# A change to a kernel

A Trainium2 kernel in Tile. Each change is traced through the code before it is run; then its result is given, and at the end why.

## The inputs

From the reference program:

~~~python
D_MODEL = 1024
BATCH = 1
SEQ = 1024
DEPTH = 1
HEAD_DIM = 64
D_MIX = D_MODEL
GDN_HEADS = (D_MIX // 2) // HEAD_DIM
GDN_WIDTH = GDN_HEADS * HEAD_DIM
SWA_Q_HEADS = (D_MIX - GDN_WIDTH) // HEAD_DIM
SWA_KV_HEADS = 2
SWA_GROUP = SWA_Q_HEADS // SWA_KV_HEADS
SWA_WIDTH = SWA_Q_HEADS * HEAD_DIM
SWA_KV_WIDTH = SWA_KV_HEADS * HEAD_DIM
WINDOW = 128
CONV_WIDTH = 4
CHUNK = 64
D_FF = ((8 * D_MODEL // 3 + 255) // 256) * 256
PROJ_WIDTH = 4 * GDN_WIDTH + 2 * GDN_HEADS + SWA_WIDTH + 2 * SWA_KV_WIDTH
EPS = 1e-6
kernel_name = 'hymba_gdn_swa_adaln'
_drawn_inputs = setup_inputs
def setup_inputs(seed: int = 0) -> dict:
    key = jax.random.key(seed)
    ks = jax.random.split(key, 20)
    f32 = jnp.float32
    nrm = lambda k, shape, scale: jax.random.normal(k, shape, f32) * scale
    gain = lambda k, shape: 1.0 + 0.1 * jax.random.normal(k, shape, f32)
    a_init = jax.random.uniform(ks[6], (DEPTH, GDN_HEADS), f32, 1.0, 16.0)
    dt = jnp.exp(jax.random.uniform(ks[7], (DEPTH, GDN_HEADS), f32, np.log(1e-3), np.log(1e-1)))
    return {
        'x': nrm(ks[0], (BATCH, SEQ, D_MODEL), 1.0),
        'c': nrm(ks[1], (BATCH, D_MODEL), 1.0),
        'w_ada': nrm(ks[2], (DEPTH, D_MODEL, 6 * D_MODEL), D_MODEL ** -0.5),
        'b_ada': nrm(ks[3], (DEPTH, 6 * D_MODEL), 0.1),
        'norm1_w': gain(ks[4], (DEPTH, D_MODEL)),
        'w_in': nrm(ks[5], (DEPTH, D_MODEL, PROJ_WIDTH), D_MODEL ** -0.5),
        'conv_w': nrm(ks[8], (DEPTH, CONV_WIDTH, 1, 3 * GDN_WIDTH), CONV_WIDTH ** -0.5),
        'a_log': jnp.log(a_init),
        'dt_bias': dt + jnp.log(-jnp.expm1(-dt)),
        'gdn_norm_w': gain(ks[9], (DEPTH, HEAD_DIM)),
        'q_norm_w': gain(ks[10], (DEPTH, HEAD_DIM)),
        'k_norm_w': gain(ks[11], (DEPTH, HEAD_DIM)),
        'sinks': nrm(ks[12], (DEPTH, SWA_Q_HEADS), 1.0),
        'w_out': nrm(ks[13], (DEPTH, D_MIX, D_MODEL), D_MIX ** -0.5),
        'norm2_w': gain(ks[14], (DEPTH, D_MODEL)),
        'w_gate': nrm(ks[15], (DEPTH, D_MODEL, D_FF), D_MODEL ** -0.5),
        'w_up': nrm(ks[16], (DEPTH, D_MODEL, D_FF), D_MODEL ** -0.5),
        'w_down': nrm(ks[17], (DEPTH, D_FF, D_MODEL), D_FF ** -0.5),
    }
def setup_inputs(seed=0):
    import zlib
    import numpy as np
    out = dict(_drawn_inputs(seed))
    spreads = {}
    factors = {'q_norm_w': 5.361, 'k_norm_w': 5.981, 'sinks': 26.984}
    for name, (base, spread) in spreads.items():
        noise = np.random.default_rng([zlib.crc32(name.encode()), seed]).standard_normal(out[name].shape)
        drawn = base * np.exp(spread * noise) if base else spread * noise
        out[name] = __import__('jax').numpy.asarray(drawn.astype(out[name].dtype))
    for name, factor in factors.items():
        out[name] = (out[name] * factor).astype(out[name].dtype)
    return out
~~~

## The kernel

This version passes the check below. Parts that the changes do not touch are left out, as marked.

~~~python
from contextlib import ExitStack
import concourse.bass as bass
import concourse.tile as tile
from concourse import mybir
from concourse.masks import make_identity
from concourse._compat import with_exitstack
F32 = mybir.dt.float32
F32R = mybir.dt.float32r
BF16 = mybir.dt.bfloat16
I32 = mybir.dt.int32
AF = mybir.ActivationFunctionType
ALU = mybir.AluOpType
AX = mybir.AxisListType
PSUM = bass.MemoryType.PSUM
P = 128
T = 1024
TH = 512
D = 1024
KT = D // P
H = 8
HD = 64
# ... lines 22 to 32 stand in the diff
LOADS = ((), (2,), (3,), (), (4,), (), (), (5,))
JOIN = (0, 0, 1, 2, 3)
POOL_AT = (("w2",), ("m3", "w3"), ("m4",), ("m5", "m6", "k0", "k1"), ("k2", "k3"), (), (), ())
POOL_AT = tuple(tuple((s[0], int(s[1])) for s in a) for a in POOL_AT)
PRELUDE = ((0, 'm'), (6, 'm'), (6, 'q2'), (2, 'm'))
GATE_HOOKS = 16
Q3_HOOKS = (0, 5)
GATE_FILL = 5
SWA_FROM = 10
SWA_HOOKS = 36
SWA_PIECES = 80
OUT_FROM = 29
EPS = 1e-6
NEG = -1.0e30
SMALL = 123
NSK = 272
@with_exitstack
def tile_hybrid_layer(
    ctx: ExitStack,
    tc: tile.TileContext,
    xT: bass.AP,
    small: bass.AP,
    rowvec: bass.AP,
    ada: bass.AP,
    ada2: bass.AP,
    wmain: bass.AP,
    wskv: bass.AP,
    wout: bass.AP,
    wgate: bass.AP,
    wup: bass.AP,
    wdown: bass.AP,
    yT: bass.AP,
):
    nc = tc.nc
    pe, dve, act, pool, sp = nc.tensor, nc.vector, nc.scalar, nc.gpsimd, nc.sync
    cp = ctx.enter_context(tc.tile_pool(name="cp", bufs=1))
    px = ctx.enter_context(tc.tile_pool(name="px", bufs=6))
    stacks = {"left": [], "right": []}
    def open_pool(name, bufs, side="left"):
        stacks[side].append(tc.alloc_tile_pool(name=name, bufs=bufs, side=side, reuse_waits="tile"))
        return stacks[side][-1]
    def close_pools(n, side="left"):
        for _ in range(n):
            stacks[side].pop().release()
    p16 = open_pool("p16", 4)
    p8 = open_pool("p8", 4)
    wp = open_pool("wp", 2)
    p4 = open_pool("p4", 2, "right")
    psp = ctx.enter_context(tc.tile_pool(name="psp", bufs=1, space=PSUM))
    psd = [tc.alloc_tile_pool(name="psd0", bufs=2, space=PSUM, reuse_waits="tile")]
    def new_banks():
        psd[0].release()
        psd[0] = tc.alloc_tile_pool(name=f"psd{len(psd)}", bufs=2, space=PSUM, reuse_waits="tile")
        psd.append(None)
    P_BUFS = {"q0": 1, "q1": 1, "qq": 2}
    def t4(name, shape=(P, T), tag=None, dt=F32):
        if tag is None:
            return px.tile(list(shape), dt, tag="s4", name=name)
        return (px if tag == "e" else p4).tile(list(shape), dt, tag="s4" + tag, name=name, bufs=2)
    def t2(name):
        return cp.tile([P, TH], F32, tag="scr", name=name, bufs=3)
    def bank(tag, name):
        if tag in ("u", "sw"):
            return psd[0].tile([P, TH], F32, tag=tag, name=name)
        return psp.tile([P, TH], F32, tag=tag, name=name, bufs=P_BUFS[tag])
    cnt = {"warm": 0, "sm": 0, "dense": 0, "all": 0}
    def sm(name, q=None):
        if q is None:
            q = cnt["sm"] % 4
            cnt["sm"] += 1
        return bank(("q0", "q1", "qq", "qq")[q], name)
    def dbank(name, tags=("u", "sw"), key="dense"):
        t = tags[cnt[key] % len(tags)]
        cnt[key] += 1
        return bank(t, name)
    def r(ap):
        return ap.bitcast(F32R)
    def bc(ap, shape):
        return ap.broadcast_to(list(shape))
    def half(hf):
# ... lines 113 to 123 left out
    pool.affine_select(out=tribd, in_=onesbd, compare_op=ALU.is_ge, fill=0.0, base=0,
# ... lines 125 to 127 left out
    for lo in (0, 64):
        pool.affine_select(out=cmask[lo:lo + 64], in_=cmask[lo:lo + 64], compare_op=ALU.is_ge,
                           fill=NEG, base=0, pattern=[[1, HD]], channel_multiplier=-1)
    xt, done = {}, {}
    def load_x(hf):
        for k in range(KT):
            if k % 2 == 0:
                xt[k // 2, hf] = t4(f"xt{k}_{hf}", (P, 2, TH), tag="abad"[2 * hf + k // 4])
# ... lines 136 to 167 left out
    def split(hi, lo, src, eng):
        act.activation(out=r(hi), in_=src, func=AF.Copy)
        last = eng.tensor_tensor(out=r(lo), in0=src, in1=hi, op=ALU.subtract)
        if eng is pool:
            done["pool"] = last
    def wunit(src, name, kt=KT, eng=None, parts=None, raw=None, steps=1):
        if parts is None:
            w = wp.tile([P, 2, KT, P], F32, tag="w", name=name)
            parts = w[:, 0], w[:, 1]
        if raw is None:
            raw = wp.tile([P, KT, P], F32, tag="wr", name=name + "r")
        sp.dma_start(out=raw[:, 0:kt], in_=src)
        for i in range(steps):
            ks_ = slice(i * kt // steps, (i + 1) * kt // steps)
            split(parts[0][:, ks_], parts[1][:, ks_], raw[:, ks_], eng or pool)
        return parts
    def mm3(out, lhs, rhs, first, last):
        pe.matmul(out, lhsT=r(lhs[0]), rhs=r(rhs[0]), start=first, stop=False)
# ... lines 186 to 194 left out
    def run(gen):
        for _ in gen:
            pass
# ... lines 198 to 204 left out
    for i in range(KT):
        pe.transpose(out=ps_c[i // 4][:, i % 4 * P:(i % 4 + 1) * P], in_=bc(c_col[:, i:i + 1], (P, P)), identity=ident)
# ... lines 207 to 212 left out
    def mod_col(u, eng=dve, bias=True):
        w = adat.pop(u)
        if eng is dve:
# ... lines 216 to 233 left out
    def ada_gen(u0, q=None):
        ps = sm(f"ps_ada{u0}", q)
        for m in range(2):
            for n in (2 * m, 2 * m + 1):
                w = adat.pop(u0 + n)
                for k in range(KT):
                    g = k % 4
                    pe.matmul(ps[32 * g:32 * g + 32, n * P:(n + 1) * P], lhsT=bc(c_col[:, k:k + 1], (P, 32)), rhs=w[:, k],
# ... lines 242 to 256 left out
    def rstd_row(rs, name, q=None):
        pr = sm(f"rowps_{name}", q)
        for i in range(4):
            pe.transpose(out=pr[:, i * P:(i + 1) * P], in_=bc(rs[:, i:i + 1], (P, P)), identity=ident)
# ... lines 261 to 267 left out
    def keep_warm(n):
        ps = sm(f"warm{cnt['warm']}", 3)
        cnt["warm"] += 1
        for _ in range(n):
            pe.transpose(out=ps[:, 0:P], in_=ident, identity=ident)
    def norm1_gen(hf, q):
        sq = {}
        for k in range(KT):
            if k in (0, 2):
                pair = t4(f"sq{k}_{hf}", (P, 2, TH))
            sq[k] = pair[:, k % 2] if k < 4 else t2(f"sq{k}_{hf}")
# ... lines 279 to 292 left out
    def modulate(hi, lo, out, x, row, a, sh, eng):
        if eng is dve:
# ... lines 295 to 305 left out
    ktok, vs, abt = None, None, cp.tile([P, NB, 16], F32, name="abt")
# ... lines 307 to 316 left out
    wides, CT = {}, {"gq": 0, "gk": 4, "gv": 8}
# ... lines 318 to 341 left out
    def query_evac(p, hf, ps):
        if hf == 0:
            kq[p] = p8.tile([P, NB, 256], F32, tag="s8", name=f"kq{p}")
        qt = t2(f"qt{p}_{hf}")
# ... lines 346 to 354 left out
    def gate_evac(p, hf, ps):
        z = t2(f"z{p}_{hf}")
# ... lines 357 to 363 left out
    BASE = {"gk": 0, "gq": 4, "gv": 8, "gz": 12, "sq": 16}
    EVAC = {"gk": key_evac, "gq": query_evac, "gv": value_evac, "gz": gate_evac, "sq": wquery_evac}
    def two_units(kinds, tags, wide=False):
        if wide:
            for kind, p in kinds:
                wides[CT[kind] + p] = psd[0].tile([P, 2, TH], F32, tag="w", name=f"ps_{kind}{p}")
        w = [wunit(wmain[BASE[kind] + p], f"w_{kind}{p}") for kind, p in kinds]
        for hf in range(2):
            for i, (kind, p) in enumerate(kinds):
                yield from proj(kind, p, (hf,), w[i], tags)
    def proj(kind, p, halves=(0, 1), w=None, tags=("u", "sw")):
        if w is None:
            w = wunit(wmain[BASE[kind] + p], f"w_{kind}{p}_{halves[0]}")
        for hf in halves:
            ps = wides[CT[kind] + p][:, hf] if CT.get(kind, 99) + p in wides else dbank(f"ps_{kind}{p}_{hf}", tags)
            yield from unit(ps, w, h_hl(hf))
            EVAC[kind](p, hf, ps)
            yield
    ATAG = ("ee", "cc", "dd", "ee", "cc", "dd", "ee", "cc")
    START = (("gk", 0), ("gk", 1), ("gq", 0), ("gq", 1))
# ... lines 384 to 390 left out
    def load_pair(k):
        for u, tag in zip((k, k + 8), ATAG[k]):
# ... lines 393 to 408 left out
        w_raw[u] = wp.tile([P, KT, P], F32, tag="wr", name=f"w_s{u}r")
# ... lines 410 to 453 left out
    for a, b, c in zip(halves(wg[0][0]), halves(wg[0][1]), halves(w_raw[0])):
# ... lines 455 to 460 left out
    ps_u = [bank(t, f"ps_{kind}{p}_0") for t, (kind, p) in zip(("u", "sw", "u", "sw"), START)]
# ... lines 462 to 492 left out
    for k in range(KT + 1):
# ... lines 494 to 507 left out
        else:
            start_lo(k - 1)
            n1 = norm1_gen(1, 3)
            next(n1)
            ktok = t4("ktok", (P, NB, P))
            vs = t4("vs", (P, NB, P))
# ... lines 514 to 525 left out
    next(n1)
    with tc.issue_after(done["x"].ins):
        w_2 = [wunit(wmain[2], "w_gk2", parts=[t4(f"w_gk2{x}", (P, KT, P), tag="e") for x in "hl"]), wunit(wmain[6], "w_gq2")]
# ... lines 529 to 531 left out
    def skv_unit(i):
        ps = dbank(f"ps_skv{i}")
        for k in range(KT):
            skv_mm(ps, i, k)
            if k < KT - 1:
                yield
        skv_out(ps, i)
        yield
    for u in (0, 1):
        EVAC[START[u][0]](START[u][1], 0, ps_u[u])
    first = skv_unit(3)
    for _ in range(START_FILL):
        next(first)
    next(n1)
# ... lines 546 to 552 left out
    def chain(*gens):
        for g in gens:
            yield from g
    def tok(name):
        return cp.tile([P, H, NB], F32, name=name)
# ... lines 558 to 563 left out
    def token_gen():
        tsc = t4("tsc", (P, 16, H, NB), tag="a")
# ... lines 566 to 568 left out
        dve.tensor_tensor(out=xa, in0=abt[:, :, 0:8].rearrange("p b h -> p h b"),
                          in1=bc(dtb_r.unsqueeze(2), (P, H, NB)), op=ALU.add)
# ... lines 571 to 588 left out
        dve.scalar_tensor_tensor(out=gt, in0=lp, scalar=-1.0, in1=bc(ealog.unsqueeze(2), (P, H, NB)),
# ... lines 590 to 620 left out
    AQ = tc.dram_tile([H, NB, P, 2, HD], F32, name="AQ")
    KD = tc.dram_tile([NB, P, 512], F32, name="KD")
    BV = tc.dram_tile([NB, P, 512], F32, name="BV")
    KQ = tc.dram_tile([NB, P, 4, 256], F32, name="KQ")
    rnq = cp.tile([P, 4, 2, NB], F32, name="rnq")
    def tok_sumsq(src, out, name, q=(None, None), copy=None):
        for g in range(2):
# ... lines 628 to 634 left out
            if copy is not None:
                act.activation(out=copy[:, half(g)], in_=ps, func=AF.Copy)
    def scale_rows(x, src, name, q=(None, None)):
        wide = t4(f"wide_{name}", (P, NB, 2, HD), tag="d")
        srcb = bc(src.rearrange("p j b -> p b j").unsqueeze(3), (P, NB, 2, HD))
# ... lines 640 to 649 left out
    def pair_stats(p):
        kn = kns[p]
        ee = ees[p] = t4(f"ee{p}", (P, 2, NB, HD), tag="a")
# ... lines 653 to 656 left out
        pool.tensor_tensor(out=ee, in0=ee, in1=bc(gtok[:, 2 * p:2 * p + 2].unsqueeze(3), (P, 2, NB, HD)), op=ALU.subtract)
        eef = ee.rearrange("p j b c -> p (j b) c")
        dve.tensor_tensor(out=eef, in0=eef, in1=bc(cmask.unsqueeze(1), (P, 16, HD)), op=ALU.min)
        act.activation(out=ee, in_=ee, func=AF.Exp)
        st = cp.tile([P, 4, NB], F32, tag="st", name=f"st{p}", bufs=2)
        kd = t4(f"kd{p}", (P, NB, 2, HD), tag="b")
# ... lines 663 to 665 left out
        rn = cp.tile([P, 4, NB], F32, tag="rn", name=f"rn{p}", bufs=2)
# ... lines 667 to 669 left out
        fk = cp.tile([P, 2, NB], F32, tag="fk", name=f"fk{p}", bufs=2)
        dve.tensor_tensor(out=fk, in0=rn[:, 0:2], in1=ed[:, 2 * p:2 * p + 2], op=ALU.mult)
        pool.tensor_tensor(out=kd, in0=kd, in1=bc(fk.rearrange("p j b -> p b j").unsqueeze(3), (P, NB, 2, HD)), op=ALU.mult)
        done["kd"] = sp.dma_start(out=KD[:, :, p * P:(p + 1) * P].rearrange("b s x -> s b x"), in_=kd.rearrange("p b j d -> p b (j d)"))
        return rn
    def pair_rows(p, rn):
# ... lines 676 to 678 left out
        s8 = lambda ap: ap.rearrange("p (b s c) -> p b s c", b=NB, s=2)
        dve.tensor_tensor(out=kq[p].rearrange("p b (s c) -> p b s c", s=4)[:, :, 0:4:3], in0=s8(kn), in1=s8(nb_row),
                          op=ALU.mult)
    def pair_products(p):
        kn, kb, ee = kns.pop(p), kq.pop(p), ees.pop(p)
        for g in range(2):
            aq = t4(f"aq{p}{g}", (P, 2, 4, 2, HD), tag="c")
            for j in range(2):
# ... lines 687 to 695 left out
                dve.tensor_tensor(out=aq[:, j], in0=pv,
                                  in1=bc(ee[:, j, 4 * g:4 * g + 4].unsqueeze(2), (P, 4, 2, HD)), op=ALU.mult)
                sp.dma_start(out=AQ[2 * p + j, 4 * g:4 * g + 4].rearrange("b s x c -> s b (x c)"),
                             in_=aq[:, j].rearrange("p b x c -> p b (x c)"))
        eg_row = load_row(1, p, f"egrow{p}")
        kb8 = kb.rearrange("p b (s x c) -> p (b s) x c", s=2, x=2)
        eg8 = eg_row.rearrange("p (s c) -> p s c", c=HD).unsqueeze(2)
        pool.tensor_tensor(out=kb8, in0=kb8, in1=bc(eg8, (P, 16, 2, HD)), op=ALU.mult)
        sp.dma_start(out=KQ[:, :, p].rearrange("b s x -> s b x"), in_=kb)
    def pair_gen(p):
        rn = pair_stats(p)
        yield
        pair_rows(p, rn)
        yield
        pair_products(p)
        yield
    XT = tc.dram_tile([P, 2, 32, 32], F32, name="XT")
    XN = tc.dram_tile([P, 32, 32], F32, name="XN")
    def solve():
        lanes = [t4(f"lanes{g}", (P, 32, 32), tag="e") for g in range(2)]
        AQv = AQ.rearrange("h b (par g r) x c -> par g (h b) r x c", par=2, g=2)
        for g in range(2):
            for par in range(2):
                sp.dma_start(out=lanes[g][par * 64:par * 64 + 64], in_=AQv[par, g][:, :, par, g * 32:(g + 1) * 32])
        tmp = t2("soltmp")
        for i in range(1, 31):
            n = i * (31 - i)
            tv = [tmp[:, g * 256:g * 256 + n].rearrange("p (k r) -> p k r", k=i) for g in range(2)]
            for g, L in enumerate(lanes):
                dve.tensor_tensor(out=tv[g], in0=bc(L[:, i, i + 1:32].unsqueeze(1), (P, i, 31 - i)),
                                  in1=bc(L[:, 0:i, i:i + 1], (P, i, 31 - i)), op=ALU.mult)
            for g, L in enumerate(lanes):
                dve.tensor_tensor(out=L[:, 0:i, i + 1:32], in0=L[:, 0:i, i + 1:32], in1=tv[g], op=ALU.add)
        for g in range(2):
            dve.memset(lanes[g].rearrange("p a b -> p (a b)")[:, 0:1024:33], 1.0)
        xn_ = t4("xnat", (P, 32, 32), tag="a")
        dve.tensor_copy(out=xn_, in_=lanes[0].rearrange("p a b -> p b a"))
        for g in range(2):
            sp.dma_start(out=XT[:, g], in_=lanes[g])
        sp.dma_start(out=XN, in_=xn_)
    def value_gen(p):
        vt = vts.pop(p)
        bv = t4(f"bv{p}", (P, NB, 2, HD), tag="b")
        for g in range(2):
            pt = sm(f"pt_v{p}{g}")
            for i in range(4):
                b = 4 * g + i
                pe.transpose(out=pt[:, i * P:(i + 1) * P], in_=vt[:, b * P:(b + 1) * P], identity=ident)
            dve.tensor_tensor(out=bv[:, 4 * g:4 * g + 4], in0=pt.rearrange("p (b j d) -> p b j d", b=4, j=2),
                              in1=bc(beta[:, 2 * p:2 * p + 2, 4 * g:4 * g + 4].rearrange("p j b -> p b j").unsqueeze(3),
                                     (P, 4, 2, HD)), op=ALU.mult)
        sp.dma_start(out=BV[:, :, p * P:(p + 1) * P].rearrange("b s x -> s b x"), in_=bv.rearrange("p b j d -> p b (j d)"))
        yield
    wqk = cp.tile([P, 1], F32, name="wqk")
    dve.tensor_scalar(out=wqk, in0=qnw, scalar1=knw, scalar2=8.0, op0=ALU.mult, op1=ALU.mult)
    ks = []
    def key_gen():
        sqk = t4("sqk", (P, 16, HD), tag="c")
        kt3 = ktok.rearrange("p b (v d) -> p (b v) d", v=2)
        act.activation(out=sqk, in_=kt3, func=AF.Square)
        ssk = cp.tile([P, 16], F32, name="ssk")
        dve.tensor_reduce(out=ssk, in_=sqk, axis=AX.X, op=ALU.add)
        dve.tensor_scalar(out=ssk, in0=ssk, scalar1=HD * EPS, scalar2=None, op0=ALU.add)
        rnk = cp.tile([P, 16], F32, name="rnk")
        rsqrt(rnk, ssk, 16, "sk")
        rnk3 = rnk.rearrange("p (b v) -> p b v", v=2)
        for v in range(2):
            ks.append(p8.tile([P, 2, T], F32, tag="s8", name=f"ks{v}"))
            kdp = t4(f"kdp{v}", (P, NB, 2, HD), tag="c")
            for dup in range(2):
                pool.tensor_tensor(out=kdp[:, :, dup], in0=ktok[:, :, v * HD:(v + 1) * HD],
                                   in1=bc(rnk3[:, :, v:v + 1], (P, NB, HD)), op=ALU.mult)
            yield
            for g in range(2):
                ps = sm(f"ps_kd{v}{g}")
                for i in range(4):
                    b = 4 * g + i
                    pe.transpose(out=ps[:, i * P:(i + 1) * P],
                                 in_=kdp[:, b].rearrange("p u d -> p (u d)"), identity=ident)
                act.activation(out=r(ks[v][:, 0, half(g)]), in_=ps, func=AF.Copy, scale=wqk)
                dve.scalar_tensor_tensor(out=r(ks[v][:, 1, half(g)]), in0=ps, scalar=wqk, in1=ks[v][:, 0, half(g)],
                                         op0=ALU.mult, op1=ALU.subtract)
# ... lines 778 to 784 stand in the diff
    def fill(n):
        with tc.high_priority():
            for _ in range(n):
                next(dense, None)
    def val(p):
        run(value_gen(p))
# ... lines 791 to 807 stand in the diff
    def wquery_gen(p):
        q = qss.pop(p)
        st = cp.tile([P, 2, NB], F32, tag="stq", name=f"stq{p}", bufs=2)
        tok_sumsq(lambda b: q[:, b * P:(b + 1) * P], st, f"sq{p}", (2, 3))
        for j in range(2):
            dve.tensor_scalar(out=st[:, j], in0=st[:, j], scalar1=HD * EPS, scalar2=SLOPE(2 * p + j) ** 2,
                              op0=ALU.add, op1=ALU.mult)
        rn = cp.tile([P, 2, NB], F32, tag="rnq_", name=f"rnq{p}", bufs=2)
        rsqrt(rn.rearrange("p a b -> p (a b)"), st.rearrange("p a b -> p (a b)"), 16, f"s{p}")
        yield
        scale_rows(q, rn, f"s{p}", (2, 3))
        qh, ql = (t4(f"q{x}{p}", tag="d") for x in "hl")
        act.activation(out=r(qh), in_=q, func=AF.Copy)
        pool.tensor_tensor(out=r(ql), in0=q, in1=qh, op=ALU.subtract)
        pool.dma_start(out=QS[0, p], in_=r(qh))
        pool.dma_start(out=QS[1, p], in_=r(ql))
        yield
    SLOPE = lambda hh: 2.0 ** -(hh + 1)
    base = cp.tile([P, 256], F32, name="base")
    basei = t2("basei")[:, 0:256].bitcast(I32)
    pool.iota(basei, pattern=[[1, 256]], base=-P, channel_multiplier=-1)
    pool.tensor_copy(out=base, in_=basei)
    pool.affine_select(out=base, in_=base, compare_op=ALU.is_ge, fill=NEG, base=P, pattern=[[-1, 256]], channel_multiplier=1)
    pool.affine_select(out=base, in_=base, compare_op=ALU.is_gt, fill=NEG, base=0, pattern=[[1, 256]], channel_multiplier=-1)
    slopes = cp.tile([P, H], F32, name="slopes")
    for g in range(2):
        for n in range(4):
            pool.memset(slopes[:, 4 * g + n:4 * g + n + 1], SLOPE(4 * g + 2 * (n % 2) + n // 2))
    queries = [wquery_gen(p) for p in range(4)]
    q0, q1, q2, q3 = queries
    values = [value_gen(p) for p in range(4)]
    v0, v1, v2, v3 = values
    for n, visit in zip(VISITS_B, (v0, v1, v2, v3, q0, q0, q1, q1, q2)):
        fill(n)
        next(visit)
    dve.scalar_tensor_tensor(out=a2, in0=modc[:, 32:40], scalar=1.0, in1=n2w, op0=ALU.add, op1=ALU.mult)
    mixed = {}
    def mixed_tile(grp, hf):
        if (grp, hf) not in mixed:
            mixed[grp, hf] = p16.tile([P, 4, 2, TH], F32, tag="s16", name=f"mix{grp}_{hf}")
        return mixed[grp, hf]
    def put_mixed(grp, b, src, eng, blks=slice(0, 4)):
        m = mixed_tile(grp, b // 4)
        bs = slice((b % 4) * P, (b % 4) * P + P)
        split(m[:, blks, 0, bs], m[:, blks, 1, bs], src, eng)
    S = [cp.tile([P, 4, P], F32, name=f"S{i}") for i in range(2)]
    for s_ in S:
        pool.memset(s_, 0.0)
    XTv = XT.rearrange("(q h b) g r c -> q b g r h c", q=2, h=H)
    XNv = XN.rearrange("(q h b) r c -> q b r h c", q=2, h=H)
    rvt = t4("rvt", (P, 2, 512))
    txs = []
    for i in range(2):
        tx = t4(f"tx{i}", (P, H, P), tag="b")
        txs.append(tx)
        for par in range(2):
            pool.memset(tx[par * 64 + 32:par * 64 + 64, :, 0:32], 0.0)
    def merge(b):
        aqb = t4(f"aqb{b}", (P, H, 2, HD), tag="a")
        sp.dma_start(out=aqb, in_=AQ[:, b].rearrange("h p x c -> p h x c"))
        tx = txs[b % 2]
        for par in range(2):
            r0 = par * 64
            for g in range(2):
                sp.dma_start(out=tx[r0 + g * 32:r0 + g * 32 + 32, :, g * 32:g * 32 + 32], in_=XTv[par, b, g])
            sp.dma_start(out=tx[r0:r0 + 32, :, 64:96], in_=XNv[par, b])
        yield
        ps = sm(f"psm{b}", 2)
        for par in range(2):
            r0 = par * 64
            r1 = r0 + 32
            for h in range(H):
                pe.matmul(ps[r1:r1 + 32, h * 32:h * 32 + 32], lhsT=aqb[r0:r0 + 32, h, par, 32:64],
                          rhs=tx[r0:r0 + 32, h, 64:96], start=True, stop=True, tile_position=(r0, r1))
        for par in range(2):
            r1 = par * 64 + 32
            act.activation(out=tx[r1:r1 + 32, :, 96:128], in_=ps[r1:r1 + 32, 0:256].rearrange("p (h c) -> p h c", h=H),
                           func=AF.Copy)
        yield
        ps = sm(f"psn{b}", 2)
# ... lines 888 to 900 left out
    def scan_chunk(c):
# ... lines 902 to 912 left out
        on = zon[:, 1].rearrange("p a t -> p (a t)")
# ... lines 914 to 928 left out
        if c < 15:
# ... lines 930 to 935 left out
            for j in range(2):
                js = slice(j * 64, j * 64 + 64)
                pool.tensor_tensor(out=s1[js, :, js], in0=s0[js, :, js],
                                   in1=bc(decbc[js, :, c:c + 1], (64, 4, HD)), op=ALU.mult)
# ... lines 940 to 945 left out
    def scan_out(b):
        zon, po = blk.pop(b)[2:4]
        z, on = zon[:, 0], zon[:, 1].rearrange("p a t -> p (a t)")
# ... lines 949 to 962 left out
        pool.tensor_tensor(out=on3, in0=on3, in1=bc(fo.unsqueeze(2), (P, H, HD)), op=ALU.mult)
# ... lines 964 to 1001 left out
    def swa_e(b, g, s, st, nk):
# ... lines 1003 to 1015 left out
        pool.tensor_tensor(out=s[:, 0:2, 0:nk], in0=s[:, 0:2, 0:nk], in1=bc(rec[:, 0:2].unsqueeze(2), (P, 2, nk)), op=ALU.mult)
# ... lines 1017 to 1019 left out
    def swa_t(b, g):
        s = sT.pop((b, g))
        pT = pTs[b, g] = t4(f"pT{b}{g}", (P, 2, 4, P), tag="d")
        for x in range(1 if b == 0 else 2):
# ... lines 1024 to 1026 left out
            with tc.high_priority():
# ... lines 1028 to 1032 left out
    def swa_o(b, g):
# ... lines 1034 to 1042 left out
        with tc.high_priority():
            put_mixed(1, b, ps[:, 0:256].rearrange("p (a t) -> p a t", a=2), dve, slice(2 * g, 2 * g + 2))
    mg = {}
    def swa_gen():
        seq = [(b, g) for b in range(NB) for g in range(2)]
        for i in range(len(seq) + 3):
            st = None
            if i < len(seq):
                for st in swa_a(*seq[i]):
                    if st is None:
# ... lines 1053 to 1055 left out
            if st is not None:
# ... lines 1057 to 1094 left out
    def modulated(out, k, hf, eng):
        x, row, a, sh = x1(k, hf), rows[2 + hf], a2[:, k:k + 1], modc[:, 24 + k:25 + k]
        if eng is dve:
# ... lines 1098 to 1102 left out
    def first_half():
        for i, k in enumerate((0, 1, 2, 3, 4, 5, 6, 7)):
# ... lines 1105 to 1130 left out
    def pace(name, gen, n):
        while paced[name] < n:
            next(gen, None)
            paced[name] += 1
    first = merge(0)
    for n, visit in PRELUDE:
        fill(n)
        next({"m": first, "q2": q2, "q3": q3}[visit])
    for c in range(2 * NB):
        b = c // 2
        if c % 2 == 0 and b + 1 < NB:
            mgen = merge(b + 1)
            next(mgen)
        if c % 2 == 0 and b:
            ogen = scan_out(b - 1)
            next(ogen)
        hooks = scan_chunk(c)
        for hook in range(3):
            with tc.high_priority():
                next(hooks)
            at = 3 * c + hook
            if at < GATE_HOOKS:
                fill(GATE_FILL)
            if at in Q3_HOOKS:
                next(q3)
            pace("swa", swa, SWA_PIECES * (at - SWA_FROM) // SWA_HOOKS)
            pace("out", out0, 2 * (at - OUT_FROM))
            if b + 1 < NB and (c % 2 == 0 and hook == 2 or c % 2 == 1 and hook == 1):
                next(mgen)
            if b and (c % 2 == 0 and hook == 2 or c % 2 == 1 and hook == 0):
                next(ogen)
    run(hooks)
    ogen = scan_out(NB - 1)
    next(ogen)
    next(ogen)
    for _ in range(12):
        next(out0, None)
    next(ogen)
    run(swa)
    run(out0)
# ... lines 1171 to 1174 left out
    for _ in range(7):
        next(out1)
    next(n2)
    for _ in range(11):
        next(out1)
    next(n2)
    first_half()
    run(out1)
# ... lines 1183 to 1191 left out
    def mm_block(ps, lhs, rhs, n, first=True):
        for i in range(n):
            (wh, wl), (xh, xl) = lhs(i), rhs(i)
            kw = {} if first else {"skip_group_check": True}
            pe.matmul(ps, lhsT=r(wh), rhs=r(xh), start=first and i == 0, stop=False, **kw)
            pe.matmul(ps, lhsT=r(wh), rhs=r(xl), start=False, stop=False, **kw)
            pe.matmul(ps, lhsT=r(wl), rhs=r(xh), start=False, stop=i == n - 1, **kw)
    def weights1(p, a):
        w = wp.tile([P, 2, KT, P], F32, tag="w", name=f"w{a}_{p}")
        raw = wp.tile([P, KT, P], F32, tag="wr", name=f"w{a}_{p}r")
# ... lines 1202 to 1207 left out
    def down_sums(d, k0, k1):
        t = rpre.tile([P, NP, P], F32, tag="r", name=f"sd{d}_{k0}")[:, 0:8].rearrange("p (a k) n -> p a k n", a=4)
# ... lines 1210 to 1219 left out
    for p in range(NP):
        w = [weights1(p, a) for a in range(2)]
        ps = {}
        for a in range(2):
            for j in range(2):
                if a == 0:
                    ps[j] = fbank(f"ps_c{j}_{p}")
                mm_block(ps[j], lambda i: (w[a][:, 0, 4 * j + i], w[a][:, 1, 4 * j + i]), lambda i: B1[4 * a + i], 4, a == 0)
                if a == 0:
                    x = t2(f"X{j}_{p}")
                    done["X"] = act.activation(out=x, in_=ps[j], func=AF.Copy)
                    sp.dma_start(out=XD[p, j], in_=x)
                if (p, a, j) in ((0, 0, 0), (1, 0, 1)):
                    next(n2, None)
# ... lines 1234 to 1237 left out
        with tc.issue_after(done["X"].ins):
            down_sums(*sums.pop(0))
            if 2 <= p < 6:
                next(second)
# ... lines 1242 to 1244 left out
    def weights2(p):
        src, out = {}, {}
        for j in range(2):
            wa, wb, ws = (px.tile([P, 2, 4, P], F32, tag="s4", name=f"w{x}{j}_{p}") for x in "abs")
# ... lines 1249 to 1256 left out
        for j, n in ORDER:
            w = wg2.tile([P, 2, 4, P], F32, tag="w", name=f"w{n}{j}_{p}")
# ... lines 1259 to 1264 left out
    for p in range(NP):
# ... lines 1266 to 1271 left out
        for j in range(2):
            xu[j] = t4(f"xu{j}_{p}", (P, 2, TH), tag="e")
            sp.dma_start(out=xu[j][:, 0], in_=XD[p, j])
        for j, n in ORDER:
# ... lines 1276 to 1280 left out
            first = n not in ("A22", "S4")
            key = {"A22": "S3", "S4": "S1"}.get(n, n)
            if first:
                bk[j, n] = fbank(f"ps_{n}{j}_{p}")
            ps = bk[j, key]
            mm_block(ps, lambda i: (w[j, n][0][:, i], w[j, n][1][:, i]), lambda i: T_[RIGHT[n], i], 4, first)
# ... lines 1287 to 1304 left out
    def load_x1(i, hf):
        x1r[i, hf] = t4(f"x1r{i}_{hf}", (P, 2, TH))
# ... lines 1307 to 1317 left out
    def right(n):
        out, k = [], sets[0]
        sets[0] += 1
        tiles = []
        for i in range(3 if k % 2 == 0 else 1):
            t = p16.tile([P, 4, 2, TH], F32, tag="s16", name=f"t{k}_{i}")
            tiles += [t[:, a:a + 1] for a in range(4)]
        if k % 2:
            for i in range(7):
                t = (sr if i < 4 else sl).tile([P, 1, 2, TH], F32, tag="t", name=f"t{k}_{i + 4}")
                tiles.append(t)
        for i in range(NP):
            if k == 0:
                if i % 2 == 0:
                    x = t4(f"t{k}_{i}r", (P, 2, TH))
                raw = x[:, i % 2:i % 2 + 1]
            else:
                raw = (rpre if i % 5 < 2 else sl).tile([P, 1, TH], F32, tag="tr", name=f"t{k}_{i}r")
            out += slices(n, i, tiles[i], raw)
        return out
    def left(src, name):
# ... lines 1339 to 1341 left out
        for k0 in range(0, NP, 4):
            n = min(4, NP - k0)
            w = wg2.tile([P, 2, 4, P], F32, tag="w", name=f"w{name}_{k0}")
# ... lines 1345 to 1361 left out
    def last(name, t, src, key, first, after):
        rhs = rhs0 if t == 0 else right(t)
        for d in range(4):
            w = left(src(d), f"{name}{d}")
            if first:
                banks[key, d] = fbank(f"ps_{name}{d}")
            mm_block(banks[key, d], w, lambda i: rhs[i], NP, first)
# ... lines 1369 to 1404 left out
def kernel(**inputs):
# ... lines 1406 to 1437 left out
    for name, a in parts.items():
        a = _np.ascontiguousarray(a)
        arrays[f"in_{name}_dram"] = a
        args.append(nc.dram_tensor(f"in_{name}_dram", a.shape, _mybir.dt.from_np(a.dtype), kind="ExternalInput").ap())
    args.append(nc.dram_tensor("out_0_dram", (KT, P, T), _mybir.dt.float32, kind="ExternalOutput").ap())
# ... lines 1443 to 1447 left out
~~~

## The check

Each version is built for the chip and then run in the instruction-level simulator with its race detector on. The run must end, and the outputs must be finite and agree with the reference within bounds. A version can fail by a data race, a semaphore race, a deadlock, NaN or inf, wrong values, a read of memory that it has not written, or a refusal by the build. The simulator fills memory that was never written with NaN and refuses most reads of bytes that still belong to an earlier tile. Tile gives a tile its slot at its first write; tiles of one tag take their slots in the order in which the code first writes them, while other ready work may be reordered; a deadlock over slots is found when the kernel is built.

## Change 1, to the kernel above

~~~diff
--- before.py
+++ after.py
@@ -22,11 +22,10 @@
 NB = T // P
 FF = 2816
 FF_CHUNKS = (6, 6, 6, 4)
-ADA_TAGS = "bcd" * 5 + "bcde" * 4 + "d"
-ADA_ITER = 14
-ADA_DVE = ()
-VISITS_A = (6, 4, 4, 4, 8, 12, 8, 4, 4, 6, 2, 10, 8, 2, 4, 2, 8, 10)
-VISITS_B = (2, 4, 8, 7, 15, 16, 2, 14, 4)
+ADA_TAGS = "bcd" * 10 + "bc"
+ADA_FROM, ADA_TO = 24, 78
+VISITS_A = (52, 66, 70, 78, 86, 98, 106, 110, 114, 120, 122, 132, 140, 142, 146, 148, 156, 166)
+VISITS_B = (2, 4, 24, 7, 15, 16, 2, 14, 4)
 WARM = (36, 16, 24, 8, 0)
 START_FILL = 6
 START_DVE = (0, 1, 2, 7)
@@ -778,7 +777,8 @@
         yield
     PAIRS = [pair_gen(p) for p in range(4)]
     token, keys = token_gen(), key_gen()
-    dense = chain(first, *(proj(kind, 2, (hf,), w_2[i]) for hf in range(2) for i, kind in enumerate(("gk", "gq"))), *(skv_unit(i) for i in range(4, NB)), proj("gk", 0, (1,)), proj("gq", 0, (1,)),
+    dense = chain(first, *(proj(kind, 2, (0,), w_2[i]) for i, kind in enumerate(("gk", "gq"))), *(skv_unit(i) for i in range(4, NB)),
+                  *(proj(kind, 2, (1,), w_2[i]) for i, kind in enumerate(("gk", "gq"))), proj("gk", 0, (1,)), proj("gq", 0, (1,)),
                   proj("gk", 1, (1,)), proj("gq", 1, (1,)), switch(), two_units((("gk", 3), ("gq", 3)), None, True),
                   two_units((("gv", 0), ("gv", 1)), None, True), two_units((("gv", 2), ("gv", 3)), None, True), switch(), *(proj("sq", p) for p in range(4)), proj("gz", 0, tags=("u",)), proj("gz", 1, tags=("u",)),
                   two_units((("gz", 2), ("gz", 3)), ("u",)))
@@ -791,17 +791,20 @@
     adas = chain(*(ada_gen(16 + 4 * i) for i in range(8)))
     for tag in ADA_TAGS:
         ada_load(tag)
-    for i in range(ADA_ITER):
-        fill(VISITS_A[0])
-        for _ in range(3 if i >= 3 else 0):
-            next(adas, None)
-    run(adas)
-    next(token)
+    at, steps = 0, 0
     p0, p1, p2, p3 = PAIRS
-    for n, visit in zip(VISITS_A[1:], (token, token, p2, p0, p2, p0, p2, p1, p0, keys, p1, p3, keys, p1, keys, p3, p3)):
-        fill(n)
-        with tc.high_priority():
+    for n, visit in zip(VISITS_A, (token, token, token, p2, p0, p2, p0, p2, p1, p0, keys, p1, p3, keys, p1, keys, p3, p3)):
+        while at < n:
+            fill(1)
+            at += 1
+            while steps < min(32, 32 * (at - ADA_FROM) // (ADA_TO - ADA_FROM)):
+                next(adas)
+                steps += 1
+        if visit is token and at == VISITS_A[0]:
             next(visit)
+        else:
+            with tc.high_priority():
+                next(visit)
     with tc.high_priority():
         solve()
     QS = tc.dram_tile([2, 4, P, T], F32R, name="QS")
~~~

### Trace

1. The diff, in order.
 - `ADA_TAGS` changes, giving new pool tags for the 32 ada weight tiles. `ADA_ITER` and `ADA_DVE` go, and `ADA_FROM, ADA_TO = 24, 78` arrive.
 - `VISITS_A` becomes 18 absolute positions, and `VISITS_B[2]` goes from 8 to 24.
 - `dense` moves the second halves of gk2 and gq2 behind `skv_unit(4..7)`.
 - The visiting loop counts fills in `at`, spreads 32 `next(adas)` between them, and drops `run(adas)`.

2. Tag count. Old: 15 + 16 + 1 = 32. New: 30 + 2 = 32, which matches eight `ada_gen(16 + 4 * i)` popping four units each. Tag b gets 11, c 11 and d 10, with `bufs=2` each in p4. Tag e now gets none. Does any later tile get stuck behind them? `w_gk2` holds the two e slots until gk2's second half, which is now later, and no ada tile queues behind it. The next printed e tiles are `lanes`, long afterwards. Closed.

3. Deadlock over b, c, d. All 32 loads stand in the code before any consumer, as before. Load 7 (tag b) waits for the third b slot, freed by an `ada_gen` matmul that reads its weight and `c_col`. The pair tiles `kd` (tag b) come after all ada tiles in code order, and the first pair visit is at 78. At 78, `32 * (78 - 24) // 54 = 32`, so all consumers are emitted by then. No consumer waits on a pair, so there is no cycle in the printed lines.

4. Dense count, needed because `token_gen` reads the whole `abt` ("abt[:, :, 0:8]"). Is every block of `abt` written before fill 52?
 - `skv_unit` has 7 + 1 = 8 yields, with `skv_out` before the last. `first` has used `START_FILL` = 6, so 2 remain, if the unprinted lines after it take none.
 - `unit` is not printed; call one projected half u yields.
 - The old version bounds u. Old v2 stood at fill 184 + 2 + 4 + 8 = 198. It needs gv2's second half, at 2 + 32 + 8u + 4u + 4u + 3u = 34 + 19u. So u ≤ 8; the natural figure with KT = 8 is 7 + 1 = 8.
 - New: 2 + 16 + 32 = 50 at the end of skv 7, which is ≤ 52. Even u = 9 would give exactly 52, with `skv_out(7)` before its yield. Closed: `abt` is whole at the first token.

5. Pair visits, u = 8, ignoring a possible yield in `switch`. gk2 second half ends at 58 and gq2 at 66, then gk0 74, gq0 82, gk1 90, gq1 98.
 - p2 at 78 needs 58 and 66.
 - p0 at 86 needs 74 and 82.
 - p1 at 114 needs 90 and 98.
 - gk3/gq3 interleave halves: gk3 ends at 122, gq3 at 130. p3 at 140 and its rows at 156 follow them.
 The three token visits (52, 66, 70) precede the first pair, so `gtok` is written first.

6. Value and query visits. `VISITS_A` ends at 166 where the old one ended at 184. v0 comes at 168, v1 172, v2 196, v3 203. Their second halves end at: gv0 154, gv1 162, gv2 186, gv3 194. All covered, v0 with 14 to spare. The raise from 8 to 24 exists for v2: with 8 it would fall at 180, short of 186. q0 comes at 218 and sq0 ends at 210; q1 at 236 against 226; q2 at 254 against 242. `PRELUDE` adds 14 to reach 268, and q3 follows after 273 against 258. The gate part ends near 322, and 16 * 5 more fills reach 348.

7. Slots of `s8` (4 in p8). kq0, kq1, kq2, kq3 are first written before ks0; kq3 at 114. ks0 is first written in the second `keys` visit at 142, whereas the first visit at 122 yields before it. By 142, p2 (110) and p0 (120) have finished `pair_products`. ks1 comes at 148, after p1's products at 146. Neither ks0 nor ks1 waits on something later in the code.

8. `wp` tag w (2 slots) and banks. `w_gq2` stays live until fill 66 instead of 34, and skv weights are made elsewhere. The next `wunit` in dense, gk0, starts after gk2's second half in code, so it waits only for work before it. `dbank` alternates u and sw in code order, two slots each, and each bank is evacuated inside its own unit. `switch` still follows everything using the old banks.

9. Interleaving token with ada. At 52, steps = 32*28//54 = 16; at 66, 24; at 70, 27, so one `ada_gen` may hold a `q0`, `q1` or `qq` bank while token's third part runs under high priority. Can they wait on each other? By the count in `sm`, the ada bank held at 70 has tag `q1` and token's third part takes a `qq` bank, so that token tile does not wait for it; the remaining ada steps read nothing of token. Likely no cycle. The Trainium skill's PSUM page warns that another group's `first_mm` clears a whole bank by quadrant, but the two live tiles do not share a bank.

10. `next(adas)` has no default and `run(adas)` is gone. Does 32 cover the generator exactly? Its yield lines are not printed. The body loops m in 2 by n in 2, popping one weight each, and the old loop gave 11 * 3 = 33 tolerant calls before draining. That fits four yields per generator, 32 in all. With fewer, StopIteration would stop the build; with more, or with an evacuation after the last yield, part of `modc` would stay unwritten. The printed lines show neither. This remains the open point.

11. Removed names. `ADA_ITER` was used only in the removed loop among printed lines. `ADA_DVE` was an empty tuple with no printed use. `at` is rebound later by "at = 3 * c + hook", harmlessly. The test "visit is token and at == VISITS_A[0]" keeps the first token visit at normal priority, as it was.

12. Weighing. No fault follows from the printed lines. The riskiest new access is token's early read of `abt` at fill 52, closed by `skv_out(ps, i)` standing before the final yield of `skv_unit(7)` at fill 50. The remaining risk is the exact 32 steps of ada. The forecast is that the version should pass.

Verdict before the run: it passes the check (chance of passing: 78 in 100).

### Result

The version passed the check. It also gave the right result on a Trainium2 chip.

## Why change 1 passed

A near version deadlocked:

~~~text
DeadlockException: Deadlock detected!
Tile ada34_799 (needed by I-800, InstDMACopy from kernel.py::232) is waiting for a slot of tag 's4e' of pool 'px' (bufs=2); all of that tag's slots are held by w_gk2h_644, w_gk2l_645.
Tile w_gq0_1_1460 (needed by I-1463, InstActivation from kernel.py::168) is waiting for a slot of tag 'w' of pool 'wp' (bufs=2); all of that tag's slots are held by w_gk0_1_1354, w_gq2_650.
Tile w_gq1_1r_1685 (needed by I-1686, InstDMACopy from kernel.py::178) is waiting for a slot of tag 'wr' of pool 'wp' (bufs=2); all of that tag's slots are held by w_gk1_1r_1585, w_gq0_1r_1461.
[cut]
~~~

From that version to this one:

~~~diff
--- before.py
+++ after.py
@@ -23,5 +23,5 @@
 FF = 2816
 FF_CHUNKS = (6, 6, 6, 4)
-ADA_TAGS = "bcd" * 5 + "bcde" * 4 + "d"
+ADA_TAGS = "bcd" * 10 + "bc"
 ADA_FROM, ADA_TO = 24, 78
 VISITS_A = (52, 66, 70, 78, 86, 98, 106, 110, 114, 120, 122, 132, 140, 142, 146, 148, 156, 166)
~~~

The easiest place to break is the lifetime of `w_gk2`. Its two halves fill both `s4e` slots (`bufs=2`), and the new `dense` keeps them until gk2's second half, now after `skv_unit(4..7)`. That half ends at fill 58 instead of 26, taking eight steps per projected half. `ADA_TAGS = "bcd" * 10 + "bc"` keeps this safe: no ada tile loaded from it uses tag e.

The near version differs only there. In its string the first e is entry 18, counted from 0, which is unit 16 + 18 = `ada34`. The message names that tile, waiting on `s4e` slots held by `w_gk2h` and `w_gk2l`. `ada_gen` pops two units in each of its first two steps, so the new pacing asks for `ada34` at step 18, reached at fill 55, just before `w_gk2`'s last use is issued. The cycle is likely closed through that order. The message is cut and does not name the pair. The waits for `w_gq0_1` and `w_gq1_1r` look like consequences.

The earlier kernel also had `ada34` on e. There gk2's second half ended at fill 26, and step 18 came at fill 54, so the slots were free in time. The deciding rule is in the code and message: when all of a tag's slots are held, a tile takes a slot only when a holder is released. The simulator and a chip run both passed.

The trace in hindsight. The forecast was right. Step 2 decided it: both e slots stay with `w_gk2` longer, and "no ada tile queues behind it".

Step 3 is false in "waits for the third b slot": tag b has `bufs=2`, so load 7 waits for one of two slots to be freed.

The other printed counts recompute: 32 tags, `abt` complete at fill 50, pairs at 78 to 166, v2 at 196 against 186, steps 16, 24 and 27 at fills 52, 66 and 70.

Step 10 rested on left-out yields of `ada_gen`. The pass settles that 32 calls raise no StopIteration and leave no needed `modc` value unwritten. Step 4's eight steps per half also rested on left-out lines; the pass shows `abt` was ready.

To carry over. When a reorder keeps a tile alive longer, list every later tile of the same pool and tag, and check whether any is requested before the holder's last use is issued.
